# A change to a kernel

A Trainium2 kernel in Tile for eight cores. Each change is traced through the code before it is run; then its result is given, and at the end why.

## The inputs

From the reference program:

~~~python
D_MODEL = 2048
BATCH = 1
SEQ = 256
DEPTH = 2
GRID_W = 64
CTX_LEN = 256
N_MIXERS = 3
EXPAND = 2
D_BRANCH = EXPAND * D_MODEL
FNET_GROUPS = 16
FNET_GROUP_DIM = D_BRANCH // FNET_GROUPS
ATTN_HEAD_DIM = 64
ATTN_Q_HEADS = D_BRANCH // ATTN_HEAD_DIM
ATTN_KV_HEADS = 8
ATTN_GROUP = ATTN_Q_HEADS // ATTN_KV_HEADS
WINDOW = 128
ATTN_BLOCK = 128
ROPE_BASE = 10000.0
GMLP_CHUNK = 128
GMLP_GROUPS = 16
GMLP_GROUP_DIM = D_BRANCH // GMLP_GROUPS
EPS = 1e-6
NEG_INF = -1e30
kernel_name = 'hybrid_fnet_swa_gmlp_prefix_dit'
_drawn_inputs = setup_float32
def setup_float32(seed: int = 0) -> dict:
    key = jax.random.key(0)
    ks = jax.random.split(key, 18)
    n_of = [len(range(m, DEPTH, N_MIXERS)) for m in range(N_MIXERS)]
    kvw2 = 2 * ATTN_KV_HEADS * ATTN_HEAD_DIM
    def nrm(k, shape, s):
        return jax.random.normal(k, shape, jnp.float32) * s
    return {
        'x': nrm(ks[0], (BATCH, SEQ, D_MODEL), 1.0),
        'c': nrm(ks[1], (BATCH, D_MODEL), 1.0),
        'ctx': nrm(ks[2], (BATCH, CTX_LEN, D_MODEL), 1.0),
        'c_ctx': nrm(ks[3], (D_MODEL,), 1.0),
        'norm_g': 1.0 + nrm(ks[4], (DEPTH, D_MODEL), 0.02),
        'ada_w': nrm(ks[5], (DEPTH, D_MODEL, 3 * D_MODEL), 0.5 * D_MODEL ** -0.5),
        'ada_b': nrm(ks[6], (DEPTH, 3 * D_MODEL), 0.02),
        'w_out': nrm(ks[7], (DEPTH, D_BRANCH, D_MODEL), D_BRANCH ** -0.5),
        'fnet_w_in': nrm(ks[8], (n_of[0], D_MODEL, 2 * D_BRANCH), D_MODEL ** -0.5),
        'fnet_w_mix': nrm(ks[9], (n_of[0], FNET_GROUPS, FNET_GROUP_DIM, FNET_GROUP_DIM), FNET_GROUP_DIM ** -0.5),
        'attn_w_in': nrm(ks[10], (n_of[1], D_MODEL, 2 * D_BRANCH + kvw2), D_MODEL ** -0.5),
        'attn_sink': nrm(ks[11], (n_of[1], ATTN_Q_HEADS), 0.5),
        'gmlp_w_in': nrm(ks[12], (n_of[2], D_MODEL, 3 * D_BRANCH), D_MODEL ** -0.5),
        'gmlp_w_s': nrm(ks[13], (n_of[2], GMLP_GROUPS, GMLP_CHUNK, GMLP_CHUNK), GMLP_CHUNK ** -0.5),
        'gmlp_b_s': 1.0 + nrm(ks[14], (n_of[2], GMLP_GROUPS, GMLP_CHUNK), 0.02),
        'gmlp_ln_g': 1.0 + nrm(ks[15], (n_of[2], D_BRANCH), 0.02),
        'gmlp_ln_b': nrm(ks[16], (n_of[2], D_BRANCH), 0.02),
        'final_g': 1.0 + nrm(ks[17], (D_MODEL,), 0.02),
    }
def setup_float32(seed=0):
    import zlib
    import numpy as np
    out = dict(_drawn_inputs(seed))
    spreads = {}
    factors = {'ctx': 4.084, 'norm_g': 8.0, 'ada_b': 4.499, 'attn_sink': 8.0, 'final_g': 2.823}
    for name, (base, spread) in spreads.items():
        noise = np.random.default_rng([zlib.crc32(name.encode()), seed]).standard_normal(out[name].shape)
        drawn = base * np.exp(spread * noise) if base else spread * noise
        out[name] = __import__('jax').numpy.asarray(drawn.astype(out[name].dtype))
    for name, factor in factors.items():
        out[name] = (out[name] * factor).astype(out[name].dtype)
    return out
def setup_inputs():
    return {k: jnp.asarray(v).astype(jnp.bfloat16) for k, v in setup_float32(0).items()}
~~~

## The kernel

This version passes the check below. Parts that the changes do not touch are left out, as marked.

~~~python
import numpy as np
import ml_dtypes
import concourse.bass as bass
from concourse import mybir
BF = mybir.dt.bfloat16
HF = mybir.dt.float16
F32 = mybir.dt.float32
AF = mybir.ActivationFunctionType
OP = mybir.AluOpType
AXL = mybir.AxisListType
AX = ("core_a", "core_b", "hbm")
GROUPS = [list(range(8))]
EPS = 1e-6
D = 2048
# ... lines 15 to 56 left out
def kernel(tc, ins, outs):
    nc = tc.nc
    sync, act, dve, pe, pool = nc.sync, nc.scalar, nc.vector, nc.tensor, nc.gpsimd
    pid = sync.partition_id()
    ch_h, ch_b, ch_f = _consts()
    t_h = nc.inline_tensor(ch_h, name="const_h")
# ... lines 63 to 68 left out
    ):
        NB = {"A": 2, "B": 4, "W": 2}
        def psum(tag, shape=(128, 512), dt=F32):
            return ps.tile(list(shape), dt, tag=tag, name="ps" + tag, bufs=NB[tag])
        class Exchanges:
            def __init__(self, outs):
                self.block = tc.collective(replica_groups=GROUPS, shared_outs=[o[:] for o in outs], sems=len(outs))
                self.cc = self.block.__enter__()
                self.due = []
            def cast(self, out, in_, **kind):
                sem = self.cc.sems[len(self.due)]
                inc = self.cc.remote_dma_broadcast_einops(out, in_, remote_sem=sem, **kind)
                self.due.append((sem, inc, out))
                return self.cc.last_trigger
            def take(self, n):
                sem, inc, out = self.due[n]
                self.cc.wait_inc(sem, inc, acquire=[out])
            def close(self):
                self.block.__exit__(None, None, None)
        AG = "R p f -> S p R f"
        A2A = "R p S f -> S p R f"
        def after(d, o):
            tc.add_manual_dep(d.ins, o.ins.name, mybir.DependencyInfo(mybir.DependencyClass.Sync, mybir.DependencyReason.DATA),
                              reason="leaves the DMA queues to an exchange")
        gate = [None]
        depth = [0]
        big = []
        def load(out, in_, bulk=True):
            d = sync.dma_start(out=out, in_=in_)
            if gate[0] is not None:
                after(d, gate[0])
                gate[0] = None
            if bulk:
                if depth[0] and len(big) >= depth[0]:
                    after(d, big[-depth[0]])
                big.append(d)
            return d
# ... lines 106 to 111 stand in the diff
        cv = sb.tile([128, 2, 2], BF, name="cv")
        CH = sb.tile([128, ch_h.shape[1]], HF, name="CH")
        CB = sb.tile([128, ch_b.shape[1]], BF, name="CB")
        IDF = sb.tile([128, 128], F32, name="IDF")
        VR = sb.tile([48, 128], BF, name="VR")
        VR2 = sb.tile([10, 128], BF, name="VR2")
        ab, ng = ins["ada_b"], ins["norm_g"]
        with nc.allow_non_contiguous_dma(reason="512 elements"):
            act.dma_start(out=cv[:, :, 0], in_=ins["c"][0, :].rearrange("(k p) -> p k", p=128))
            act.dma_start(out=cv[:, :, 1], in_=ins["c_ctx"][:].rearrange("(k p) -> p k", p=128))
        act.dma_start(out=CH[:, 0:128], in_=t_h[:, 0:128])
# ... lines 123 to 125 left out
        CS = CH[:, 128:1152].rearrange("p (m f) -> p m f", m=2)
        IDH = CH[:, 0:128]
        ROT = CH[:, 1152:1280]
        COS, SIN = CH[:, 1280:1536], CH[:, 1536:1792]
        COSQ, SINQ = CH[:, 1792:2048], CH[:, 2048:2304]
        SELM, SELS = CH[:, 2304:2432], CH[:, 2432:2560]
        IDB, ONEB = CB[:, 0:128], CB[:, 128:256]
        MASK = CB[:, 256:1280].rearrange("p (b f) -> p b f", b=2)
        ada = ins["ada_w"]
        def load_ada(layer, c0):
            t = sb.tile([128, 2, 1024], BF, tag="ada", name="ada", bufs=6)
            load(t[:], ada[layer, :, c0 : c0 + 1024].rearrange("(k p) f -> p k f", p=128))
            return t
        own = [ab[0:1, bass.ds(pid * 256 + 4096, 256)]]
# ... lines 140 to 152 stand in the diff
        XJ = sb.tile([64, 2, D], HF, tag="hT1", name="XJ")
        XN, junk = XJ[:, 0], XJ[:, 1].bitcast(BF)
        act.activation(junk[:, 0:1024], X[:, 0:1024], AF.Square, accum_out=ss[:, 0:1])
        mh = sb.tile([128, 1], F32, name="mh")
        dve.memset(mh[:], -0.5)
        dve.tensor_tensor_reduce(out=junk[:, 1024:], in0=X[:, 1024:], in1=X[:, 1024:], scale=1.0, scalar=0.0,
                                 op0=OP.mult, op1=OP.add, accum_out=ss[:, 1:2])
        rx = sb.tile([64, 1], F32, name="rx")
        dve.tensor_tensor(out=rx[:], in0=ss[:, 0:1], in1=ss[:, 1:2], op=OP.add)
        dve.tensor_scalar(out=rx[:], in0=rx[:], scalar1=1.0 / D, scalar2=EPS, op0=OP.mult, op1=OP.add)
        pool.tensor_tensor(out=rx[:], in0=rx[:], in1=mh[0:64], op=OP.pow)
        xnT = sb.tile([128, 2, 16, 32], HF, tag="s2a", name="xnT")
        XT = [sb.tile([128, 2, 8, 8, 32], HF, tag="w16b", name="XT", bufs=2) for s in range(2)]
        for hf in range(2):
            dve.tensor_scalar(out=XN[:, hf * 1024 : hf * 1024 + 1024], in0=X[:, hf * 1024 : hf * 1024 + 1024],
                              scalar1=rx[:], scalar2=None, op0=OP.mult)
        pts = []
        for hf in range(2):
            pt = psum("B", (128, 8, 64), HF)
            for k in range(8):
# ... lines 173 to 184 stand in the diff
                    pe.matmul(out[:, j, :], tiles[:, k, (t0 + j) * 128 : (t0 + j) * 128 + 128], sv[:, k, :],
# ... lines 186 to 229 stand in the diff
                    next(fill, None)
                for t in range(2):
                    pe.matmul(pu[t][:], hT[s][:, k, t * 128 : t * 128 + 128], WU[:, k, :], start=(k == 0), stop=(k == 15))
        U = [sb.tile([128, 2, 512], HF, tag="U", name="U") for s in range(2)]
        PQ = [sb.tile([128, 2, 2, 2, 256], HF, tag="q8", name="PQ", bufs=2) for s in range(2)]
        SZ = [sb.tile([128, 4, 256], HF, tag="SZ", name="SZ") for s in range(2)]
        Y = [sb.tile([128, 4, 256], HF, tag="Y", name="Y") for s in range(2)]
        def u_ev(s, pu):
            act.copy(U[s][:, 0], pu[0][:])
            (act.copy if s else dve.tensor_copy)(U[s][:, 1], pu[1][:])
        def z_pair(s, zp):
            pz = psum("A", (128, 2, 256))
            for i in range(2):
                zt = zp * 2 + i
                for k in range(16):
                    pe.matmul(pz[:, i], WZ[:, k, zt * 128 : zt * 128 + 128], hT[s][:, k, :], start=(k == 0), stop=(k == 15))
            act.activation(SZ[s][:, zp * 2 : zp * 2 + 2], pz[:], AF.Silu)
        def dft(s):
            for g in range(2):
                for ct in range(2):
                    pp = psum("B")
                    for m in range(2):
                        c0 = g * 256 + ct * 128
                        pe.matmul(pp[:], U[s][:, m, c0 : c0 + 128], CS[:, m], start=(m == 0), stop=(m == 1))
                    act.copy(PQ[s][:, g, ct].rearrange("p i n -> p (i n)"), pp[:])
        def mix(s):
            for g in range(2):
                pf = psum("B", (128, 2, 256))
                for dt in range(2):
                    n = 0
                    for ct in range(2):
                        for i in range(2):
                            c0 = g * 256 + dt * 128
                            pe.matmul(pf[:, dt], M4[:, ct, i, c0 : c0 + 128], PQ[s][:, g, ct, i], start=(n == 0), stop=(n == 3))
                            n += 1
                dve.tensor_tensor(out=Y[s][:, 2 * g : 2 * g + 2], in0=pf[:], in1=SZ[s][:, 2 * g : 2 * g + 2], op=OP.mult)
        M4 = sb.tile([128, 2, 2, 512], HF, name="M4")
        def fold():
            for ct in range(2):
                for i in range(2):
                    pm = psum("B")
                    for k in range(2):
                        pe.matmul(pm[:], CS[:, k, i * 256 + ct * 128 : i * 256 + ct * 128 + 128],
                                  WM[:, k].rearrange("p g d -> p (g d)"), start=(k == 0), stop=(k == 1))
                    act.activation(M4[:, ct, i], pm[:], AF.Copy, scale=1.0 if i == 0 else -1.0)
        xT = sb.tile([128, 2, 512], F32, name="xT")
        def resid():
            for m in range(2):
                px = psum("B", (128, 512), BF)
                for t in range(4):
                    pe.transpose(px[:, t * 128 : t * 128 + 128], XO[:, t, m * 128 : m * 128 + 128], IDB)
                act.copy(xT[:, m], px[:])
        def w_out0(s, m, fill=None):
            if True:
                for r2 in range(4):
                    pp = psum("AB"[r2 % 2], (128, 2, 256))
                    for rr in range(2):
                        c0 = (r2 * 2 + rr) * 256 + m * 128
                        for k in range(4):
                            if fill is not None and k % 2 == 0:
                                next(fill, None)
# ... lines 291 to 343 stand in the diff
        ada_g0 = [load_ada(0, 4096), load_ada(0, 5120)]
        ada_s1 = [load_ada(1, 0), load_ada(1, 1024)]
        ada_c1 = [load_ada(1, 2048), load_ada(1, 3072)]
        WKV = sb.tile([128, 16, 128], BF, name="WKV")
        WQ = sb.tile([128, 16, 512], BF, name="WQ")
        with nc.allow_non_contiguous_dma(reason="64 columns"):
            load_cols(WKV[:, :, 0:64], w_at, 0, 16, pid * 64 + 4096)
            load_cols(WKV[:, :, 64:128], w_at, 0, 16, pid * 64 + 4608)
        for k in range(0, 16, 4):
            load_cols(WQ, w_at, k, k + 4, pid * 512)
        load(CB[:, 256:], t_b[:, 256:], False)
        load(IDF[:], t_f[:], False)
        FGB = sb.tile([128, 256], BF, name="FGB")
        load(FGB[:], ins["final_g"][:].unsqueeze(0).to_broadcast([128, 256]), False)
        SK = sb.tile([128, 8], BF, name="SK")
        load(SK[:], ins["attn_sink"][0:1, :].to_broadcast([128, 8]), False)
        x1T = sb.tile([128, 2, 512], F32, name="x1T")
        H1 = [sb.tile([128, 8, 2, 256], HF, tag="hT%d" % s, name="H1") for s in range(2)]
        epsc = sb.tile([128, 1], F32, name="epsc")
        dve.memset(epsc[:], EPS)
        ones8 = sb.tile([128, 128], F32, name="ones8")
# ... lines 365 to 371 stand in the diff
                for hf in range(2):
                    for j in range(8):
                        for k in range(2):
                            pe.matmul(out[:, i * 16 + hf * 8 + j, :], ts[hf][:, k, j * 128 : j * 128 + 128], sv[:, k, :],
                                      start=(k == 0), stop=(k == 1))
                        n += 1
                        if n % step == 0:
                            yield
        def modulation(pa, part):
            dve.tensor_copy(part[:].rearrange("p s (i f) -> p s i f", i=3),
                            pa[:].rearrange("p (i s t) v -> p s i (t v)", i=3, s=8))
        def modulation2(got):
            dve.tensor_reduce(out=mo[:].rearrange("p i t v -> p (i t v)"), in_=got[:].rearrange("p r f -> p f r"),
                              axis=AXL.X, op=OP.add)
            vb = VT[:, 48:54].rearrange("p (i t) -> p i t", i=3).unsqueeze(3).to_broadcast([128, 3, 2, 2])
            dve.tensor_tensor(out=mo[:], in0=mo[:], in1=vb, op=OP.add)
            vg = VT[:, 56:58].unsqueeze(2).to_broadcast([128, 2, 2])
            dve.scalar_tensor_tensor(out=mo[:, 2], in0=mo[:, 2], scalar=1.0, in1=vg, op0=OP.add, op1=OP.mult)
        def reduce_x1(s, m):
# ... lines 391 to 393 left out
            if True:
                p = pr[s][m]
                t4 = sb.tile([128, 4, 256], HF, tag="t4", name="t4")
                dve.tensor_tensor(out=t4[:], in0=p[:, 0:4], in1=p[:, 4:8], op=OP.add)
                t2 = sb.tile([128, 2, 256], HF, tag="w1", name="t2", bufs=7)
                dve.tensor_tensor(out=t2[:], in0=t4[:, 0:2], in1=t4[:, 2:4], op=OP.add)
                t1 = sb.tile([128, 256], F32, tag="w1", name="t1", bufs=7)
                dve.tensor_tensor(out=t1[:], in0=t2[:, 0], in1=t2[:, 1], op=OP.add)
                xo = x1T[:, m, s * 256 : s * 256 + 256]
                dve.scalar_tensor_tensor(out=xo, in0=t1[:], scalar=mo[:, 0, m, s : s + 1],
                                         in1=xT[:, m, s * 256 : s * 256 + 256], op0=OP.mult, op1=OP.add)
                sq = sb.tile([128, 256], BF, tag="sq", name="sq", bufs=2)
                act.activation(sq[:], xo, AF.Square)
                out.append(sq)
        def sumsq(s):
            psq = psum("W", (128, 2))
            for t in range(2):
# ... lines 411 to 417 stand in the diff
            dve.tensor_reduce(out=rs[:], in_=sq8[s][:].rearrange("p r t -> p t r"), axis=AXL.X, op=OP.add)
            dve.tensor_scalar(out=rs[:], in0=rs[:], scalar1=1.0 / D, scalar2=EPS, op0=OP.mult, op1=OP.add)
            pool.tensor_tensor(out=rs[:], in0=rs[:], in1=mh[:].to_broadcast([128, 2]), op=OP.pow)
            dg = sb.tile([128, 2, 128], F32, tag="w1", name="dg", bufs=7)
            for t in range(2):
                dve.tensor_scalar(out=dg[:, t], in0=IDF[:], scalar1=rs[:, t : t + 1], scalar2=None, op0=OP.mult)
            return dg
        def norm_h2(s, dg):
            rinv = psum("W", (128, 256))
            pe.matmul(rinv[:], ones8[:], dg[:].rearrange("p t q -> p (t q)"), start=True, stop=True)
            h1 = sb.tile([128, 2, 256], HF, tag="w1", name="h1", bufs=7)
            for m in range(2):
                t = sb.tile([128, 256], F32, tag="w1", name="h1t", bufs=7)
                dve.scalar_tensor_tensor(out=t[:], in0=x1T[:, m, s * 256 : s * 256 + 256], scalar=mo[:, 2, m, s : s + 1],
                                         in1=rinv[:], op0=OP.mult, op1=OP.mult)
                dve.tensor_scalar(out=h1[:, m], in0=t[:], scalar1=mo[:, 1, m, s : s + 1], scalar2=None, op0=OP.add)
            ex.cast(H1[s][:].rearrange("p r m n -> p r (m n)"), h1[:].rearrange("p m n -> p (m n)"), repeat=AG)
        po = [[sb.tile([128, 8, 256], HF, tag="pp", name="po", bufs=4) for m in range(2)] for s in range(2)]
        pr = [[sb.tile([128, 8, 256], HF, tag="pr", name="pr", bufs=2) for m in range(2)] for s in range(2)]
        got = sb.tile([128, 8, 12], F32, name="agot1")
        part = sb.tile([128, 8, 12], F32, name="apart1")
        ex = Exchanges([pr[0][0], pr[0][1], got, sq8[0], H1[0]])
        pa = psum("W", (128, 48, 2))
# ... lines 441 to 445 left out
        pu = [psum("B"), psum("B")]
        for k in range(8):
            for _ in range(3):
                next(fill, None)
            u_mm(1, pu, k, k + 1, fill)
        for _ in fill:
            pass
        modulation(pa, part)
        ex.cast(got[:], part[:], rearrange=A2A)
        for n in range(3):
            ex.take(n)
        u_mm(1, pu, 8, 16)
        modulation2(got)
        reduce_x1(0, 0)
        reduce_x1(0, 1)
        u_ev(1, pu)
        WZ1 = sb.tile([128, 16, 512], BF, tag="w16a", name="WZ1")
        for k in range(0, 16, 4):
# ... lines 464 to 472 stand in the diff
        ex.take(4)
        ex.close()
        mix(1)
        WO1 = sb.tile([128, 32, 256], BF, tag="w16c", name="WO1")
        for k in range(0, 32, 8):
            load(WO1[:, k : k + 8], ins["w_out"][1, k * 128 : k * 128 + 1024, bass.ds(pid * 256, 256)].rearrange("(k p) f -> p k f", p=128))
        gotg = sb.tile([128, 8, 4], F32, name="gotg")
        partg = sb.tile([128, 8, 4], F32, name="partg")
        ex = Exchanges([pr[1][0], pr[1][1], gotg, sq8[1], H1[1]])
        pa = psum("W", (128, 16, 2))
        fill = ada_fill(pa, (ada_g1,), 1)
        w_out0(1, 0)
        ex.cast(pr[1][0][:], po[1][0][:], rearrange=A2A)
        w_out0(1, 1, fill)
        ex.cast(pr[1][1][:], po[1][1][:], rearrange=A2A)
        for _ in fill:
            pass
        dve.tensor_copy(partg[:].rearrange("p s f -> p (s f)"), pa[:].rearrange("p j v -> p (j v)"))
# ... lines 491 to 496 stand in the diff
        QR = sb.tile([128, 4, 256], HF, tag="s2b", name="QR")
        SZ1 = sb.tile([128, 4, 256], F32, tag="ada", name="SZ1", bufs=6)
        def rope(dst, src, cos, sin):
            pr_ = psum("W", (128, 256))
            pe.matmul(pr_[:], ROT, src, start=True, stop=True)
            ta = sb.tile([128, 256], HF, tag="w1", name="ropa", bufs=7)
            tb = sb.tile([128, 256], F32, tag="w1", name="ropb", bufs=7)
            dve.tensor_tensor(out=ta[:], in0=src, in1=cos, op=OP.mult)
            dve.tensor_tensor(out=tb[:], in0=pr_[:], in1=sin, op=OP.mult)
            dve.tensor_tensor(out=dst, in0=ta[:], in1=tb[:], op=OP.add)
        kb = sb.tile([128, 256], HF, name="kb")
        def kv(s):
            pk = psum("B", (128, 256))
            for k in range(16):
                pe.matmul(pk[:], WKV[:, k, :], H1[s][:, k // 2, k % 2, :], start=(k == 0), stop=(k == 15))
# ... lines 512 to 525 stand in the diff
            for k in range(16):
                if fill is not None:
                    next(fill, None)
                pe.matmul(pq[:], WQ[:, k, p * 128 : p * 128 + 128], H1[0][:, k // 2, k % 2, :], start=(k == 0), stop=(k == 15))
            qb = sb.tile([128, 256], HF, tag="qb", name="qb", bufs=2)
            act.copy(qb[:], pq[:])
            qbs[p] = qb
        def q_rope(p):
            rope(QR[:, p], qbs[p][:], COSQ, SINQ)
        pzs = [None] * 4
        def z1_mm(p, k0=0, k1=16):
            if k0 == 0:
                pzs[p] = psum("A", (128, 256))
            pz = pzs[p]
            for k in range(k0, k1):
                pe.matmul(pz[:], WZ1[:, k, p * 128 : p * 128 + 128], H1[0][:, k // 2, k % 2, :], start=(k == 0), stop=(k == 15))
            if k1 < 16:
                return
            act.activation(SZ1[:, p], pz[:], AF.Silu)
# ... lines 545 to 551 stand in the diff
                              axis=AXL.X, op=OP.add)
            dve.tensor_tensor(out=g1[:], in0=g1[:], in1=VT[:, 54:56].unsqueeze(2).to_broadcast([128, 2, 2]), op=OP.add)
# ... lines 554 to 562 stand in the diff
                for t in range(2):
                    pe.transpose(px[:, t, m * 128 : m * 128 + 128], x1T[:, m, t * 128 : t * 128 + 128], IDF[:])
            act.copy(X1N[:], px[:])
        NM = sb.tile([128, 4, 2, 128], BF, name="NM")
        pool.memset(NM[:], 0.0)
        MT = sb.tile([128, 4, 256], BF, tag="s2a", name="MT")
# ... lines 569 to 588 stand in the diff
            for b in range(2):
                for e in range(2):
                    rows = slice(64 * e, 64 * e + 64)
                    pe.matmul(pscs[e][:, b], QR[rows, p, b * 128 : b * 128 + 128], KT[rows, 256:512], start=True, stop=True)
            for e in range(2):
                dve.tensor_reduce(out=mc[:, :, e], in_=pscs[e][:], axis=AXL.X, op=OP.max)
            dve.scalar_tensor_tensor(out=NM[:, p].rearrange("p b (e r) -> p b e r", e=2)[:, :, :, 0], in0=mc[:], scalar=-1.0,
                                     in1=NX[:, p], op0=OP.mult, op1=OP.min)
            dve.tensor_tensor(out=ES[:, p], in0=NM[:, p].rearrange("p b (e r) -> p b e r", e=2)[:, :, :, 0],
                              in1=SKF[:, 2 * p : 2 * p + 2].unsqueeze(1).to_broadcast([128, 2, 2]), op=OP.add)
        def maxima2(p):
            pm = psum("W", (128, 2, 128), BF)
            for b in range(2):
                pe.transpose(pm[:, b], NM[:, p, b], IDB)
            act.copy(MT[:, p], pm[:].rearrange("p b q -> p (b q)"))
            act.activation(ES[:, p], ES[:, p], AF.Exp)
        Y1 = sb.tile([128, 4, 256], HF, name="Y1")
        YG = [sb.tile([128, 8, 256], HF, tag="pp", name="YG", bufs=4) for p in range(4)]
        PTs = [None] * 4
        def scores(p):
            PT = sb.tile([128, 2, 4, 256], HF, tag="q8", name="PT", bufs=2)
            PTs[p] = PT
            for kp in range(2):
                pst = [psum("B", (128, 2, 256)) for _ in range(2)]
                for e in range(2):
                    rows = slice(64 * e, 64 * e + 64)
                    pe.matmul(pst[e][:], SELM[rows, :], MT[rows, p].unsqueeze(1).to_broadcast([64, 2, 256]), start=True, stop=False)
                for t in range(2):
                    kt = kp * 2 + t
                    for e in range(2):
                        rows = slice(64 * e, 64 * e + 64)
# ... lines 620 to 626 left out
        def values(p):
# ... lines 628 to 635 left out
            for kt in range(4):
                for e in range(2):
                    rows = slice(64 * e, 64 * e + 64)
# ... lines 639 to 644 left out
            dg = sb.tile([128, 4, 128], HF, tag="dgr", name="dgr", bufs=2)
            dve.tensor_tensor(out=dg[:], in0=IDH.unsqueeze(1).to_broadcast([128, 4, 128]),
                              in1=rd[:].unsqueeze(2).to_broadcast([128, 4, 128]), op=OP.mult)
            num = sb.tile([128, 256], F32, tag="w1", name="num", bufs=7)
            dve.tensor_tensor(out=num[:], in0=pov[:], in1=SZ1[:, p], op=OP.mult)
            return dg, num
        def scaled(p, dg, num):
            prb = psum("A", (128, 256))
            for b in range(2):
                for e in range(2):
                    pe.matmul(prb[64 * e : 64 * e + 64, b * 128 : b * 128 + 128], ONEB[:, 0:64], dg[:, b * 2 + e], start=True, stop=True)
            dve.tensor_tensor(out=Y1[:, p], in0=num[:], in1=prb[:], op=OP.mult)
            ex.cast(YG[p][:], Y1[:, p], repeat=AG)
        pw = []
        def w_out1(p):
            if not pw:
                pw.extend([psum("W", (128, 256)), psum("W", (128, 256))])
            for t in range(2):
                for r in range(8):
                    pe.matmul(pw[t][:], YG[p][:, r, t * 128 : t * 128 + 128], WO1[:, r * 4 + p, :],
                              start=(p == 0 and r == 0), stop=(p == 3 and r == 7))
        kv(0)
        q_mm(0)
# ... lines 668 to 702 stand in the diff
        v_nat(1)
        c_max(1)
        maxima2(0)
        scores(0)
        c_max(2)
        maxima2(1)
        scores(1)
        v = values(0)
# ... lines 711 to 718 left out
        v = values(2)
        ex.take(0)
        w_out1(0)
        scaled(2, *v)
        v = values(3)
        ex.take(1)
        w_out1(1)
        scaled(3, *v)
# ... lines 727 to 748 stand in the diff
~~~

## The check

Each version is built for the chip and then run in the instruction-level simulator with its race detector on. The run must end, and the outputs must be finite and agree with the reference within bounds. A version can fail by a data race, a semaphore race, a deadlock, NaN or inf, wrong values, a read of memory that it has not written, or a refusal by the build. The simulator fills memory that was never written with NaN and refuses most reads of bytes that still belong to an earlier tile. Tile gives a tile its slot at its first write; tiles of one tag take their slots in the order in which the code first writes them, while other ready work may be reordered; a deadlock over slots is found when the kernel is built.

## Change 1, to the kernel above

~~~diff
--- before.py
+++ after.py
@@ -106,6 +106,8 @@
         warm = sb.tile([128, 2], F32, name="warm")
         dve.memset(warm[:], 0.0)
         act.activation(warm[:, 0:1], warm[:, 1:2], AF.Silu)
+        zt = sb.tile([128, 512], HF, tag="U", name="zt")
+        pool.memset(zt[:], 0.0)
         X = sb.tile([64, D], BF, tag="hT0", name="X")
         load(X[0:32, :], ins["x"][0, bass.ds(pid * 32, 32), :])
         load(X[32:64, :], ins["ctx"][0, bass.ds(pid * 32, 32), :])
@@ -140,13 +142,12 @@
         own += [ab[1:2, bass.ds(pid * 256 + j * 2048, 256)] for j in range(3)]
         own += [ng[1:2, bass.ds(pid * 256, 256)]]
         w_in, w_at = ins["fnet_w_in"], ins["attn_w_in"]
-        adaA = [load_ada(0, 0), load_ada(0, 2048)]
+        adaA = [load_ada(0, c0) for c0 in (0, 1024, 2048, 3072)]
         WU = sb.tile([128, 16, 512], BF, tag="w16a", name="WU")
         WZ = sb.tile([128, 16, 512], BF, tag="w16c", name="WZ")
         def load_cols(dst, w, k0, k1, col):
             n = dst.shape[2]
             load(dst[:, k0:k1, :], w[0, k0 * 128 : k1 * 128, bass.ds(col, n)].rearrange("(k p) f -> p k f", p=128))
-        load_cols(WU, w_in, 0, 4, pid * 512)
         sv = sb.tile([128, 2, 2], HF, name="sv")
         act.activation(sv[:], cv[:], AF.Silu)
         ss = sb.tile([64, 2], F32, name="ss")
@@ -173,12 +174,35 @@
                 pe.transpose(pt[:, k], XN[:, hf * 1024 + k * 128 : hf * 1024 + k * 128 + 128], IDH[0:64, 0:64])
             pts.append(pt)
             (act.copy, dve.tensor_copy)[hf](xnT[:, 0, hf * 8 : hf * 8 + 8], pt[:, :, 0:32])
-        agot = [sb.tile([128, 8, 32], F32, name="agot%d" % i) for i in range(2)]
-        ex = Exchanges([XT[0], XT[0], XT[1], XT[1], agot[0], agot[1]])
+        agot = sb.tile([128, 8, 64], F32, name="agot")
+        ex = Exchanges([XT[0], XT[0], XT[1], XT[1], agot])
         def send_xt(s, hf):
             return ex.cast(XT[s][:, hf].rearrange("p r k t -> p r (k t)"),
                            xnT[:, s, hf * 8 : hf * 8 + 8].rearrange("p k t -> p (k t)"), repeat=AG)
         send_xt(0, 0)
+        gate[0] = send_xt(0, 1)
+        for k in range(0, 12, 4):
+            load_cols(WU, w_in, k, k + 4, pid * 512)
+        load_cols(WU, w_in, 12, 14, pid * 512)
+        load_cols(WU, w_in, 14, 16, pid * 512)
+        def load_z(zp):
+            for k in range(0, 16, 8):
+                load(WZ[:, k : k + 8, zp * 256 : zp * 256 + 256],
+                     w_in[0, k * 128 : k * 128 + 1024, bass.ds(pid * 512 + 4096 + zp * 256, 256)].rearrange("(k p) f -> p k f", p=128))
+        depth[0] = 4
+        load_z(0)
+        load(CH[:, 128:1152], t_h[:, 128:1152], False)
+        WM = sb.tile([128, 2, 2, 256], BF, name="WM")
+        for g in range(2):
+            load(WM[:, :, g, :], ins["fnet_w_mix"][0, g].rearrange("(t p) d -> p t d", p=128), False)
+        load_z(1)
+        load(CH[:, 1152:], t_h[:, 1152:], False)
+        depth[0] = 3
+        for j, src in enumerate(own):
+            load(VR2[2 * j : 2 * j + 2, :], src.rearrange("o (r f) -> (o r) f", f=128), False)
+        XO = sb.tile([128, 4, 256], BF, tag="s2b", name="XO")
+        load(XO[:, 0:2, :], ins["x"][0, :, bass.ds(pid * 256, 256)].rearrange("(t p) f -> p t f", p=128), False)
+        load(XO[:, 2:4, :], ins["ctx"][0, :, bass.ds(pid * 256, 256)].rearrange("(t p) f -> p t f", p=128), False)
         def ada_mm(out, tiles, t0, nt):
             for j in range(nt):
                 for k in range(2):
@@ -186,44 +210,38 @@
                               start=(k == 0), stop=(k == 1))
         VT = sb.tile([128, 58], F32, name="VT")
         hT = [sb.tile([128, 16, 256], HF, tag="hT%d" % s, name="hT") for s in range(2)]
-        md = [None, None]
-        adagot = [None, None]
-        def ada_first(hf, tiles):
-            pa = psum("W", (128, 2, 8, 2))
-            for i in range(2):
-                ada_mm(pa[:, i], tiles[i], 0, 8)
-            part = sb.tile([128, 32], F32, tag="apart", name="apart", bufs=2)
-            dve.tensor_copy(part[:], pa[:].rearrange("p i j v -> p (i j v)"))
-            adagot[hf] = agot[hf]
-            return ex.cast(agot[hf][:], part[:], repeat=AG)
-        def ada_mod(hf):
-            m = sb.tile([128, 2, 8, 2], F32, tag="amod", name="amod", bufs=2)
-            md[hf] = m
-            dve.tensor_reduce(out=m[:].rearrange("p i j v -> p (i j v)"), in_=adagot[hf][:].rearrange("p r f -> p f r"),
+        md = sb.tile([128, 2, 16, 2], F32, name="md")
+        def ada_mod():
+            dve.tensor_reduce(out=md[:].rearrange("p i j v -> p (i j v)"), in_=agot[:].rearrange("p r f -> p f r"),
                               axis=AXL.X, op=OP.add)
-            vs = VT[:, hf * 8 : hf * 8 + 8].unsqueeze(2).to_broadcast([128, 8, 2])
-            vc = VT[:, 16 + hf * 8 : 24 + hf * 8].unsqueeze(2).to_broadcast([128, 8, 2])
-            vg = VT[:, 32 + hf * 8 : 40 + hf * 8].unsqueeze(2).to_broadcast([128, 8, 2])
-            dve.tensor_tensor(out=m[:, 0], in0=m[:, 0], in1=vs, op=OP.add)
-            dve.tensor_tensor(out=m[:, 1], in0=m[:, 1], in1=vc, op=OP.add)
-            dve.scalar_tensor_tensor(out=m[:, 1], in0=m[:, 1], scalar=1.0, in1=vg, op0=OP.add, op1=OP.mult)
+            vs = VT[:, 0:16].unsqueeze(2).to_broadcast([128, 16, 2])
+            vc = VT[:, 16:32].unsqueeze(2).to_broadcast([128, 16, 2])
+            vg = VT[:, 32:48].unsqueeze(2).to_broadcast([128, 16, 2])
+            dve.tensor_tensor(out=md[:, 0], in0=md[:, 0], in1=vs, op=OP.add)
+            dve.tensor_tensor(out=md[:, 1], in0=md[:, 1], in1=vc, op=OP.add)
+            dve.scalar_tensor_tensor(out=md[:, 1], in0=md[:, 1], scalar=1.0, in1=vg, op0=OP.add, op1=OP.mult)
         def make_h(s, hf):
             for kk in range(8):
                 o = hT[s][:, hf * 8 + kk, :].rearrange("p (r t) -> p r t", r=8)
-                dve.tensor_scalar(out=o, in0=XT[s][:, hf, :, kk, :], scalar1=md[hf][:, 1, kk, s : s + 1],
-                                  scalar2=md[hf][:, 0, kk, s : s + 1], op0=OP.mult, op1=OP.add)
-        ev = ada_first(0, adaA)
+                dve.tensor_scalar(out=o, in0=XT[s][:, hf, :, kk, :], scalar1=md[:, 1, hf * 8 + kk, s : s + 1],
+                                  scalar2=md[:, 0, hf * 8 + kk, s : s + 1], op0=OP.mult, op1=OP.add)
         vt_ps = psum("W", (128, 48), BF)
         pe.transpose(vt_ps[:], VR[:], IDB[0:48, 0:48])
         act.copy(VT[:, 0:48], vt_ps[:])
-        gate[0] = ev
-        send_xt(0, 1)
-        ex.take(0)
-        ex.take(1)
-        adaB = [load_ada(0, 1024), load_ada(0, 3072)]
-        load_cols(WU, w_in, 4, 8, pid * 512)
-        ada_mod(0)
+        pa = psum("W", (128, 4, 8, 2))
+        for i in range(4):
+            ada_mm(pa[:, i], adaA[i], 0, 8)
+        part = sb.tile([128, 64], F32, name="apart")
+        dve.tensor_copy(part[:], pa[:].rearrange("p i j v -> p (i j v)"))
+        ex.cast(agot[:], part[:], repeat=AG)
+        for n in range(3):
+            ex.take(n)
+        pd = psum("A")
+        for _ in range(9):
+            pe.matmul(pd[:], zt[:, 0:128], zt[:], start=True, stop=True)
+        ada_mod()
         make_h(0, 0)
+        make_h(0, 1)
         def u_mm(s, pu, k0, k1, fill=None):
             for k in range(k0, k1):
                 if fill is not None:
@@ -291,53 +309,25 @@
                             pe.matmul(pp[:, rr], WO0[k // 2][:, k % 2, c0 : c0 + 128], Y[s][:, k], start=(k == 0), stop=(k == 3))
                     (dve.tensor_copy if r2 % 2 else act.copy)(po[s][m][:, r2 * 2 : r2 * 2 + 2], pp[:])
         pu = [psum("B"), psum("B")]
-        u_mm(0, pu, 0, 4)
-        ev = ada_first(1, adaB)
-        ex.take(2)
-        ex.take(3)
-        gate[0] = ev
-        load_cols(WU, w_in, 8, 12, pid * 512)
-        load_cols(WU, w_in, 12, 14, pid * 512)
-        load_cols(WU, w_in, 14, 16, pid * 512)
-        def load_z(zp):
-            for k in range(0, 16, 8):
-                load(WZ[:, k : k + 8, zp * 256 : zp * 256 + 256],
-                     w_in[0, k * 128 : k * 128 + 1024, bass.ds(pid * 512 + 4096 + zp * 256, 256)].rearrange("(k p) f -> p k f", p=128))
-        load_z(0)
-        load(CH[:, 128:1152], t_h[:, 128:1152], False)
-        WM = sb.tile([128, 2, 2, 256], BF, name="WM")
-        for g in range(2):
-            load(WM[:, :, g, :], ins["fnet_w_mix"][0, g].rearrange("(t p) d -> p t d", p=128), False)
-        load_z(1)
-        load(CH[:, 1152:], t_h[:, 1152:], False)
-        depth[0] = 3
-        for j, src in enumerate(own):
-            load(VR2[2 * j : 2 * j + 2, :], src.rearrange("o (r f) -> (o r) f", f=128), False)
-        XO = sb.tile([128, 4, 256], BF, tag="s2b", name="XO")
-        load(XO[:, 0:2, :], ins["x"][0, :, bass.ds(pid * 256, 256)].rearrange("(t p) f -> p t f", p=128), False)
-        load(XO[:, 2:4, :], ins["ctx"][0, :, bass.ds(pid * 256, 256)].rearrange("(t p) f -> p t f", p=128), False)
-        u_mm(0, pu, 4, 8)
-        ada_mod(1)
-        make_h(0, 1)
+        u_mm(0, pu, 0, 16)
         for hf in range(2):
             dve.tensor_copy(xnT[:, 1, hf * 8 : hf * 8 + 8], pts[hf][:, :, 32:64])
             send_xt(1, hf)
+        ex.take(3)
         ex.take(4)
-        ex.take(5)
         ex.close()
-        u_mm(0, pu, 8, 16)
         u_ev(0, pu)
         z_pair(0, 0)
         make_h(1, 0)
         dft(0)
         fold()
         make_h(1, 1)
+        z_pair(0, 1)
+        mix(0)
+        resid()
         v2_ps = psum("W", (128, 10), BF)
         pe.transpose(v2_ps[:], VR2[:], IDB[0:10, 0:10])
         act.copy(VT[:, 48:58], v2_ps[:])
-        z_pair(0, 1)
-        mix(0)
-        resid()
         WO0 = [sb.tile([128, 2, D], BF, tag="w16b", name="WO0", bufs=2) for _ in range(2)]
         for k in range(4):
             load(WO0[k // 2][:, k % 2], ins["w_out"][0, bass.ds(pid * 512 + k * 128, 128), :])
@@ -365,7 +355,7 @@
         dve.memset(ones8[:], 1.0)
         mo = sb.tile([128, 3, 2, 2], F32, name="mo")
         sqs = [None, None]
-        sq8 = [sb.tile([128, 8, 2], F32, name="sq8") for s in range(2)]
+        sq8 = [sb.tile([128, 8, 2], F32, tag="sq8", name="sq8", bufs=2) for s in range(2)]
         def ada_fill(out, tiles, step):
             n = 0
             for i, ts in enumerate(tiles):
@@ -411,7 +401,7 @@
                 for m in range(2):
                     pe.matmul(psq[:, t : t + 1], sqs[s][m][:, t * 128 : t * 128 + 128], ONEB[:, 0:1], start=(m == 0), stop=(m == 1))
             sq1 = sb.tile([128, 2], F32, tag="sq1", name="sq1", bufs=2)
-            dve.tensor_copy(sq1[:], psq[:])
+            act.copy(sq1[:], psq[:])
             ex.cast(sq8[s][:], sq1[:], repeat=AG)
         def norm_h1(s):
             rs = sb.tile([128, 2], F32, tag="rs", name="rs", bufs=2)
@@ -464,9 +454,9 @@
             load_cols(WZ1, w_at, k, k + 4, pid * 512 + 5120)
         ada_g1 = [load_ada(1, 4096), load_ada(1, 5120)]
         z_pair(1, 0)
+        dft(1)
         sumsq(0)
         ex.take(3)
-        dft(1)
         dg = norm_h1(0)
         z_pair(1, 1)
         norm_h2(0, dg)
@@ -491,6 +481,8 @@
         ex.cast(gotg[:], partg[:], rearrange=A2A)
         SKF = sb.tile([128, 8], F32, name="SKF")
         dve.tensor_copy(SKF[:], SK[:])
+        NSK = sb.tile([128, 8], F32, name="NSK")
+        dve.tensor_scalar(out=NSK[:], in0=SK[:], scalar1=-1.0, scalar2=None, op0=OP.mult)
         KT = sb.tile([128, 512], HF, name="KT")
         VTT = sb.tile([128, 512], HF, name="VTT")
         VA = sb.tile([128, 4, 64], HF, name="VA")
@@ -512,14 +504,14 @@
             n0 = s * 256
             dst = kb[:] if s == 0 else KT[:, n0 : n0 + 256]
             act.copy(dst[0:64], pk[0:64, :])
-            dve.tensor_copy(dst[64:128], pk[0:64, :])
+            act.copy(dst[64:128], pk[0:64, :])
             act.copy(VTT[64:128, n0 : n0 + 256], pk[64:128, :])
         def v_nat(s):
             n0 = s * 256
             pv = psum("W", (128, 2, 64), HF)
             for t in range(2):
                 pe.transpose(pv[:, t], VTT[64:128, n0 + t * 128 : n0 + t * 128 + 128], IDH[64:128, 64:128])
-            dve.tensor_copy(VA[:, 2 * s : 2 * s + 2], pv[:])
+            act.copy(VA[:, 2 * s : 2 * s + 2], pv[:])
         qbs = [None] * 4
         def q_mm(p, fill=None):
             pq = psum("A", (128, 256))
@@ -545,7 +537,9 @@
             if p == 3:
                 act.activation(warm[:, 0:1], warm[:, 1:2], AF.Exp)
         GB = sb.tile([128, 256], F32, name="GB")
-        X1N = sb.tile([128, 2, 256], F32, name="X1N")
+        X1N = sb.tile([128, 2, 256], F32, tag="Y", name="X1N")
+        GBF = sb.tile([128, 256], F32, name="GBF")
+        X1F = sb.tile([128, 2, 256], F32, tag="SZ", name="X1F")
         def gate1b(gotg):
             g1 = sb.tile([128, 2, 2], F32, name="g1")
             dve.tensor_reduce(out=g1[:].rearrange("p t v -> p (t v)"), in_=gotg[:].rearrange("p r f -> p f r"),
@@ -554,9 +548,12 @@
             pg = psum("W", (128, 256))
             for m in range(2):
                 gw = sb.tile([128, 128], F32, tag="gw", name="gw", bufs=2)
-                dve.tensor_copy(gw[:], g1[:, m, 0:1].to_broadcast([128, 128]))
+                act.copy(gw[:], g1[:, m, 0:1].to_broadcast([128, 128]))
                 pe.matmul(pg[:, m * 128 : m * 128 + 128], gw[:], IDF[:], start=True, stop=True)
             act.copy(GB[:], pg[:])
+            dve.tensor_tensor(out=GBF[:], in0=GB[:], in1=FGB[:], op=OP.mult)
+            for t in range(2):
+                dve.tensor_tensor(out=X1F[:, t], in0=X1N[:, t], in1=FGB[:], op=OP.mult)
         def natural():
             px = psum("W", (128, 2, 256))
             for m in range(2):
@@ -569,20 +566,26 @@
         ES = sb.tile([128, 4, 2, 2], F32, name="ES")
         NX = sb.tile([128, 4, 2, 2], F32, name="NX")
         def x_max(p):
-            mx = sb.tile([128, 2, 2], F32, tag="mx", name="mx", bufs=2)
             pscs = [psum("B", (128, 2, 256)) for _ in range(2)]
             for b in range(2):
                 for e in range(2):
                     rows = slice(64 * e, 64 * e + 64)
-                    pe.matmul(pscs[e][:, b], QR[rows, p, b * 128 : b * 128 + 128], KT[rows, 0:256], start=True, stop=True)
+                    pe.matmul(pscs[e][:, b], QR[rows, p, b * 128 : b * 128 + 128], KT[rows, 0:256], start=True, stop=False)
+                for e in range(2):
+                    pe.matmul(pscs[e][:, b, 128 - 128 * b : 256 - 128 * b], IDB, MASK[:, b, 128 - 128 * b : 256 - 128 * b],
+                              start=False, stop=True)
+            sc = sb.tile([128, 2, 2, 256], BF, tag="pr", name="sc", bufs=2)
             for e in range(2):
-                psc = pscs[e]
-                for b in range(2):
-                    jk = sb.tile([128, 256], BF, tag="jk", name="jk", bufs=2)
-                    dve.tensor_tensor_reduce(out=jk[:], in0=psc[:, b], in1=MASK[:, b, 0:256], scale=1.0,
-                                             scalar=SKF[:, 2 * p + e : 2 * p + e + 1], op0=OP.add, op1=OP.max,
-                                             accum_out=mx[:, b, e : e + 1])
-            dve.tensor_scalar(out=NX[:, p], in0=mx[:], scalar1=-1.0, scalar2=None, op0=OP.mult)
+                act.copy(sc[:, e], pscs[e][:])
+            m1 = sb.tile([128, 2, 2, 128], BF, tag="t4", name="m1")
+            dve.tensor_tensor(out=m1[:], in0=sc[:, :, :, 0:128], in1=sc[:, :, :, 128:256], op=OP.max)
+            m2 = sb.tile([128, 2, 2, 64], BF, tag="m2", name="m2", bufs=1)
+            dve.tensor_tensor(out=m2[:], in0=m1[:, :, :, 0:64], in1=m1[:, :, :, 64:128], op=OP.max)
+            mx = sb.tile([128, 2, 2], F32, tag="mx", name="mx", bufs=2)
+            dve.tensor_reduce(out=mx[:], in_=m2[:], axis=AXL.X, op=OP.max)
+            dve.scalar_tensor_tensor(out=NX[:, p], in0=mx[:].rearrange("p e b -> p b e"), scalar=-1.0,
+                                     in1=NSK[:, 2 * p : 2 * p + 2].unsqueeze(1).to_broadcast([128, 2, 2]),
+                                     op0=OP.mult, op1=OP.min)
         def c_max(p):
             mc = sb.tile([128, 2, 2], F32, tag="mc", name="mc", bufs=2)
             pscs = [psum("B", (128, 2, 256)) for _ in range(2)]
@@ -668,35 +671,36 @@
         rope(KT[:, 0:256], kb[:], COS, SIN)
         v_nat(0)
         q_mm(1)
-        q_rope(0)
         ex.take(0)
         reduce_x1(1, 0)
+        q_rope(0)
         q_mm(2)
         ex.take(1)
         reduce_x1(1, 1)
-        ex.take(2)
-        natural()
         q_rope(1)
         q_mm(3)
+        sumsq(1)
+        ex.take(2)
+        ex.take(3)
         q_rope(2)
-        sumsq(1)
-        ex.take(3)
+        natural()
         z1_mm(0)
+        dg = norm_h1(1)
         q_rope(3)
-        dg = norm_h1(1)
         z1_mm(1)
         norm_h2(1, dg)
         x_max(0)
+        gate1b(gotg)
         x_max(1)
         z1_mm(2)
         x_max(2)
-        gate1b(gotg)
         z1_mm(3, 0, 8)
         x_max(3)
         ex.take(4)
         ex.close()
-        XF = [sb.tile([128, 8, 129], F32, tag="w16b", name="XF", bufs=2) for t in range(2)]
-        ex = Exchanges(YG + XF)
+        XF = [sb.tile([128, 8, 256], BF, tag="w16b", name="XF", bufs=2) for t in range(2)]
+        S8 = [sb.tile([128, 8, 1], F32, tag="S8", name="S8", bufs=2) for t in range(2)]
+        ex = Exchanges(YG + [XF[0], S8[0], XF[1], S8[1]])
         kv(1)
         z1_mm(3, 8, 16)
         c_max(0)
@@ -727,22 +731,30 @@
         for p in range(2, 4):
             ex.take(p)
             w_out1(p)
-        X2 = sb.tile([128, 2, 256], F32, name="X2")
-        XG = sb.tile([128, 2, 129], F32, name="XG")
+        XG = sb.tile([128, 2, 256], BF, name="XG")
+        s2 = sb.tile([128, 2], F32, name="s2")
         for t in range(2):
-            dve.tensor_tensor(out=X2[:, t], in0=pw[t][:], in1=GB[:], op=OP.mult)
-            dve.tensor_tensor(out=X2[:, t], in0=X2[:, t], in1=X1N[:, t], op=OP.add)
-            jq = sb.tile([128, 256], F32, tag="w1", name="jq", bufs=7)
-            act.activation(jq[:], X2[:, t], AF.Square, accum_out=XG[:, t, 128:129])
-            dve.tensor_tensor(out=XG[:, t, 0:128].bitcast(BF), in0=X2[:, t], in1=FGB[:], op=OP.mult)
+            tg = sb.tile([128, 256], F32, tag="w1", name="tg", bufs=7)
+            dve.tensor_tensor(out=tg[:], in0=pw[t][:], in1=GBF[:], op=OP.mult)
+            dve.tensor_tensor(out=XG[:, t], in0=tg[:], in1=X1F[:, t], op=OP.add)
             ex.cast(XF[t][:], XG[:, t], repeat=AG)
+            X2 = sb.tile([128, 256], F32, tag="w1", name="X2", bufs=7)
+            dve.tensor_tensor(out=X2[:], in0=pw[t][:], in1=GB[:], op=OP.mult)
+            dve.tensor_tensor(out=X2[:], in0=X2[:], in1=X1N[:, t], op=OP.add)
+            act.activation(X2[:], X2[:], AF.Square, accum_out=s2[:, t : t + 1])
+            ex.cast(S8[t][:], s2[:, t : t + 1], repeat=AG)
+        st = sb.tile([128, 2], F32, name="st")
         for t in range(2):
-            ex.take(4 + t)
-            st = sb.tile([128, 1], F32, tag="st", name="st", bufs=2)
-            dve.tensor_reduce(out=st[:], in_=XF[t][:, :, 128:129].rearrange("p r o -> p o r"), axis=AXL.X, op=OP.add)
-            dve.tensor_scalar(out=st[:], in0=st[:], scalar1=1.0 / D, scalar2=EPS, op0=OP.mult, op1=OP.add)
-            pool.tensor_tensor(out=st[:], in0=st[:], in1=mh[:], op=OP.pow)
+            ex.take(5 + 2 * t)
+            dve.tensor_reduce(out=st[:, t : t + 1], in_=S8[t][:].rearrange("p r o -> p o r"), axis=AXL.X, op=OP.add)
+            dve.tensor_scalar(out=st[:, t : t + 1], in0=st[:, t : t + 1], scalar1=1.0 / D, scalar2=EPS, op0=OP.mult, op1=OP.add)
+            pool.tensor_tensor(out=st[:, t : t + 1], in0=st[:, t : t + 1], in1=mh[:], op=OP.pow)
+        ex.take(4)
+        ex.take(6)
+        ex.close()
+        for t in range(2):
             XOUT = sb.tile([128, 8, 256], BF, tag="pr", name="XOUT", bufs=2)
-            dve.tensor_scalar(out=XOUT[:], in0=XF[t][:].bitcast(BF)[:, :, 0:256], scalar1=st[:], scalar2=None, op0=OP.mult)
-            sync.dma_start(out=outs[0][0, t * 128 : t * 128 + 128, :], in_=XOUT[:].rearrange("p r f -> p (r f)"))
-        ex.close()
+            for h in range(2):
+                dve.tensor_scalar(out=XOUT[:, h * 4 : h * 4 + 4], in0=XF[t][:, h * 4 : h * 4 + 4], scalar1=st[:, t : t + 1], scalar2=None, op0=OP.mult)
+                sync.dma_start(out=outs[0][0, t * 128 : t * 128 + 128, h * 1024 : h * 1024 + 1024],
+                               in_=XOUT[:, h * 4 : h * 4 + 4].rearrange("p r f -> p (r f)"))
~~~

### Trace

1. Hunks in order.
- `zt`, tag "U", zeroed on the pool engine.
- `adaA` becomes four tiles. The first `load_cols(WU…)` moves.
- `agot` becomes one [128,8,64] tile. The first exchange has 5 outs. `send_xt(0, 1)` becomes the gate. WU, WZ, CH, WM, VR2 and XO loads move up, with `depth[0] = 4` and then 3.
- `md` is one tile. `ada_mod` runs once. Nine matmuls write `pd` (PSUM "A").
- `u_mm(0, pu, 0, 16)` runs whole. Takes are renumbered. `v2_ps` moves after `resid()`.
- `sq8` gets a tag and two buffers. `psq` is copied by ScalarE. `dft(1)` moves before `sumsq(0)`.
- `NSK` is new. Copies in `kv`, `v_nat` and `gate1b` move to ScalarE.
- X1N goes to tag "Y" and X1F to "SZ". GBF is new.
- `x_max` adds the mask on the PE, copies to `sc` (tag "pr") and folds through `m1` (tag "t4") and `m2`.
- The attention prologue is reordered. The last exchange has 8 outs: YG, XF[0], S8[0], XF[1], S8[1].
- The tail sends BF rows and squares apart, and stores halves.

2. First exchange numbering. Casts in order: `send_xt(0, 0)`=0, `send_xt(0, 1)`=1, agot=2, `send_xt(1, hf)`=3 and 4. `sems=len(outs)` is 5. `for n in range(3): ex.take(n)` covers XT[0] both halves and agot before `ada_mod()` and `make_h(0, …)`. Takes 3 and 4 come right after their own casts. Every index has one cast and one take.

3. Modulation layout. `adaA` holds columns 0, 1024 (shift) and 2048, 3072 (scale). `pa` is (4,8,2), 64 values, flattened into `part` of 64, gathered to [8,64] and reduced as p f r. Element i*16+j*2+v maps onto md[i//2, (i%2)*8+j, v]. `make_h` uses md[:, 1] as scale and md[:, 0] as shift with index hf*8+kk. VT columns 0:16, 16:32 and 32:48 match the old slices for hf=0 and 1. VT[:, 0:48] is copied before `ada_mod`.

4. Can the gate hang? The gated load is the first WU load. The trigger needs xnT's second half, which needs X. X and all four adaA loads were issued on sync ahead of it. The agot exchange needs `part`, hence adaA and sv, not WU. No cycle. With `depth[0] = 4`, `big` already holds X's two, adaA's four and WU's five, so `big[-4]` exists.

5. PSUM "B" has four slots. `pts` holds two until `dve.tensor_copy(xnT[:, 1…], pts[hf]…)`, and `pu` takes the other two. `u_mm(0)` needs no further B tile, and `dft(0)` comes after `u_ev(0, pu)` and the pts copies. "A": `pd` takes one of two and is never read, so it frees after its ninth matmul. "W": vt_ps, pa, then v2_ps later. All drain.

6. Slots in the early part. `zt` is 1024 bytes in the U tag, whose U tile is 2048. It is read only by the nine matmuls, which come before `u_ev(0)`. Tag "ada" has six buffers: adaA fills four, ada_g0 two, and ada_s1 waits for adaA, released by `pa`'s matmuls. VT[:, 48:58] is now written later, but its readers are `modulation2`, `gate1b` and nothing earlier. `dft(1)` reads U[1], written by the earlier `u_ev(1, pu)`.

7. Tags Y and SZ. X1N is 2·256·4 = 2048 bytes, equal to Y's 4·256·2. Its first write in `natural()` follows `w_out0(1, 1, fill)`, the last reader of Y[1]. X1F is 2048 bytes and its tag's last reader is `mix(1)`. `gate1b` now runs after `x_max(0)`; X1N is written by `natural()`, gotg by take(2), and FGB by its load.

8. Does the reordered third exchange still match? pr[1][0]=0, pr[1][1]=1, gotg=2, sq8=3, H1=4. Takes 0 and 1 precede their `reduce_x1`. `sumsq(1)` casts before `ex.take(3)`, and `norm_h1(1)` follows. `norm_h2` casts 4 before `ex.take(4)`. Tag "qb" has two buffers: `q_mm(2)` follows `q_rope(0)` and `q_mm(3)` follows `q_rope(1)`. Tag "w1": `dg` lives across one rope, two more tiles of seven.

9. `x_max` accumulation. For pscs[0]: QK b=0 with start=True on columns 0:256; mask b=0 without start on 128:256; QK b=1 with start; mask b=1 on 0:128 of its half. As the Trainium skill's PSUM page states, first_mm clears bits of the whole bank but leaves data. QK b=1 clears b=0's bits after that half is finished, so nothing later adds there. The unmasked half's own matmul has stop=False; the same page says last_mm has no observable effect on hardware. IDB and MASK are both BF, the K dimension is 128 on each, and the product is the mask itself, provided its entries are finite; the constant's lines are left out.

10. Does masking only one 128-column block lose a mask? If the window is symmetric with 128, the own block is wholly allowed and the other block is the one masked. Even if a masked key remained, the maximum would only shift the exponent: NM feeds both MT and ES. The sink formerly entered as the reduce's start; now `op1=OP.min` with NSK = −sink gives min(−mx, −sink). This is the same quantity up to BF rounding of `sc`, and it cancels.

11. `x_max` shapes. `sc` is [e,b,256], m1 [e,b,128], m2 [e,b,64], mx [e,b]. The rearrange p e b -> p b e meets NX[:, p] as [b,e], and NSK's broadcast puts e last. Only `act.copy` reads PSUM, from one tile. The DVE inputs are SBUF.

12. `sc` in tag "pr" while the exchange is open. `sc` is 2048 bytes in a 4096 slot held before by pr[1][m], a shared output. Peers' writes end at takes 0 and 1; the readers are `reduce_x1(1, m)`, both before `x_max(0)`. Nobody casts into pr again. Would the block hold the tile until `ex.close()`? Its exit code is not printed. Should it do so, take(4) and close need only `norm_h2(1)`, not `x_max`, so a wait on them forms no visible cycle. `m1` in "t4" follows t4's last read.

13. Last exchange: YG=0..3; then per t XF, S8, giving 4,5 and 6,7. Eight sems, eight casts. `ex.take(5 + 2 * t)` yields 5 and 7 before S8 is read; takes 4 and 6 precede XOUT. XF is 4096 bytes in an 8192 slot. AG with f=256 and f=1 matches [8,256] and [8,1].

14. Tail arithmetic: pw·GB·FGB + X1N·FGB equals the old (pw·GB+X1N)·FGB. The square sums use X2 without FGB, as before. `act.activation(X2, X2, Square)` is an exact in-place pass. s2 columns are disjoint by t. XOUT halves h·4 cover ranks 0–3 and 4–7, columns h·1024.

15. ScalarE copies: `dst[64:128]` from pk[0:64] crosses partitions from quadrant start to quadrant start, and the PSUM source is allowed for ScalarE. `pv` is an HF read at aligned addresses. `gw` from a broadcast column is an ordinary read. Space: X2 and jk go, while GBF, NSK, m2 and md come, so growth is nil.

16. Weighing: no count, slot or shape disagrees. The riskiest new access is `sc` over pr's slot inside the open exchange, closed by `ex.take(1)` and `reduce_x1(1, 1)` ahead of `x_max(0)`. Next is the mask accumulation, closed by its order per b. The forecast is a pass, with residual doubt on the unseen block exit.

Verdict before the run: it passes the check (chance of passing: 79 in 100).

### Result

The version passed the check.

## Why change 1 passed

A near version deadlocked:

~~~text
concourse.bass_interp.DeadlockException: Deadlock detected!
Tile S8_1444 (needed by I-1445, InstRemoteDMABroadcastHostgenTriggerAnt from kernel.py::76) is waiting for a slot of tag 'S8' (without tag= or offset=, a tile's tag is its name) of pool 'sb' (bufs=1); all of that tag's slots are held by S8_1443.
If the tiles on a line above must be live at the same time, raise bufs= for their tag or give some of them another tag.
Core 0, ins I-1446, InstRegisterAlu from kernel.py::76 deadlocked waiting for instruction I-1445, InstRemoteDMABroadcastHostgenTriggerAnt from kernel.py::76 to start in instruction I-1446
[cut]
~~~

From that version to this one:

~~~diff
--- before.py
+++ after.py
@@ -356,5 +356,5 @@
         mo = sb.tile([128, 3, 2, 2], F32, name="mo")
         sqs = [None, None]
-        sq8 = [sb.tile([128, 8, 2], F32, name="sq8") for s in range(2)]
+        sq8 = [sb.tile([128, 8, 2], F32, tag="sq8", name="sq8", bufs=2) for s in range(2)]
         def ada_fill(out, tiles, step):
             n = 0
@@ -700,5 +700,5 @@
         ex.close()
         XF = [sb.tile([128, 8, 256], BF, tag="w16b", name="XF", bufs=2) for t in range(2)]
-        S8 = [sb.tile([128, 8, 1], F32, name="S8") for t in range(2)]
+        S8 = [sb.tile([128, 8, 1], F32, tag="S8", name="S8", bufs=2) for t in range(2)]
         ex = Exchanges(YG + [XF[0], S8[0], XF[1], S8[1]])
         kv(1)
~~~

The near version broke on the slot count of the small exchange buffers. `ex = Exchanges(YG + [XF[0], S8[0], XF[1], S8[1]])` makes both `S8` tiles outputs of one open exchange, so both must hold a slot at once. The passing line, `S8 = [sb.tile([128, 8, 1], F32, tag="S8", name="S8", bufs=2) for t in range(2)]`, gives the tag two slots.

The near version has no tag and no `bufs=` there. The message states the rule: without `tag=`, a tile's tag is its name, and pool `sb` has `bufs=1`. So `S8_1443` took the only slot. `S8_1444`, needed by I-1445 (`InstRemoteDMABroadcastHostgenTriggerAnt`), waited. The message places I-1445 at `kernel.py::76`, which by the printed line counts is `self.cc = self.block.__enter__()`, so the block's entry already needs the second tile, before any cast. `S8[0]` is read only later, by the `dve.tensor_reduce` in the second `t` loop, so the first tile could not be released before the second was needed.

The `sq8` line got the same two-slot form. There the two tiles belong to successive exchanges, `sq8[0]` to one and `sq8[1]` to the next, and the kernel before the change passed with the untagged form. The message names only `S8`.

On a chip. No chip run of this version is shown, and a pass in the simulator leaves that open.

The trace in hindsight. The forecast was right, but the trace never tested what the near version broke. Step 13 counts "Eight sems, eight casts" correctly but not the slots of tag S8; step 1 notes "`sq8` gets a tag and two buffers" without following it.

Step 15 is right that space does not grow ("growth is nil"), but its list is incomplete and does not balance. GBF adds 1024 bytes, NSK 32, `m2` 512, the two `S8` buffers 64, the second `sq8` buffer 64 and `s2` 8, while `md` (256) only replaces the two `amod` buffers; `X2` (2048) and the two `jk` buffers (1024) go, but `XG` drops by only 8 bytes, while `X1N` leaves its own 2048 and `X1F` reuses a slot. The printed sums therefore fall.

Steps 9 and 12 rested on left-out mask constants and the block's exit. The pass settles both for the simulator.

To carry over. When new tiles become outputs of one open exchange in a Tile kernel, count those of each tag that must be live together and compare with the tag's `bufs`, since a tile with no tag and no `bufs=` uses its name and the pool's count.
